# A change to a kernel

A Trainium2 kernel in raw Bass. Each change is traced through the code before it is run; then its result is given, and at the end why.

## The inputs

From the reference program:

~~~python
D_MODEL = 1024
BATCH = 1
SEQ = 1024
DEPTH = 1
DEC_BATCH = 8
DEC_SEQ = 8
PAST_LEN = 8192
PAGE_SIZE = 128
N_BRANCH = 4
W_BR = D_MODEL // 2
POOL_WINDOWS = (2, 4, 8, 16)
N_POOL_GROUPS = 4
POOL_GW = W_BR // N_POOL_GROUPS
POOL_PREV = max(POOL_WINDOWS) - 1
SCONV_K = 3
CCONV_K = 31
CHUNK = 128
N_SGU_GROUPS = 4
SGU_GW = W_BR // N_SGU_GROUPS
N_MEM = 256
N_XHEADS = 4
XHEAD_DIM = D_MODEL // N_XHEADS
D_FF = 4 * D_MODEL
EPS = 1e-6
SPLIT_POINTS = (W_BR, 2 * W_BR, 3 * W_BR, 4 * W_BR, 6 * W_BR, 8 * W_BR)
PROJ_W = 8 * W_BR + N_BRANCH * D_MODEL
kernel_name = 'gated_parallel_pool_conv_sgu_conformer_decoder_step'
~~~

The reference program's inputs, by name, type and shape:

~~~text
x_prompt: float32 [1, 1024, 1024]
x_sample: float32 [8, 8, 1024]
state_pool: float32 [1, 8, 15, 512]
state_sconv: float32 [1, 8, 2, 512]
state_cconv: float32 [1, 8, 30, 512]
cache_mem_k: float32 [1, 8, 256, 4, 256]
cache_mem_v: float32 [1, 8, 256, 4, 256]
mem_prompt: float32 [1, 256, 1024]
norm_mix_g: float32 [1, 1024]
w_in: float32 [1, 1024, 8192]
pool_w: float32 [1, 4, 128, 128]
pool_scale: float32 [1, 512]
sconv_w: float32 [1, 3, 512]
sgu_ln_g: float32 [1, 512]
sgu_ln_b: float32 [1, 512]
sgu_w: float32 [1, 4, 128, 128]
sgu_b: float32 [1, 4, 128]
cconv_w: float32 [1, 31, 512]
cconv_b: float32 [1, 512]
cconv_ln_g: float32 [1, 512]
cconv_ln_b: float32 [1, 512]
w_branch: float32 [1, 4, 512, 1024]
b_gate: float32 [1, 4, 1024]
w_mix_out: float32 [1, 1024, 1024]
norm_x_g: float32 [1, 1024]
norm_mem_g: float32 [1, 1024]
w_xq: float32 [1, 1024, 1024]
w_xk: float32 [1, 1024, 1024]
w_xv: float32 [1, 1024, 1024]
w_xo: float32 [1, 1024, 1024]
norm_ffn_g: float32 [1, 1024]
w_ff1: float32 [1, 1024, 4096]
w_ff2: float32 [1, 4096, 1024]
norm_f_g: float32 [1024]
~~~

## The kernel

This version passes the check below. Parts that the changes do not touch are left out, as marked.

~~~python
from contextlib import ExitStack
import concourse.bass as bass
from concourse import mybir
F32 = mybir.dt.float32
F32R = mybir.dt.float32r
ALU = mybir.AluOpType
ACT = mybir.ActivationFunctionType
AX_X = mybir.AxisListType.X
P = 128
D_MODEL = 1024
SEQ = 1024
DEC_B, DEC_L = 8, 8
N_SAMPLE = DEC_B * DEC_L
T = SEQ + N_SAMPLE
W_BR = 512
KT = D_MODEL // P
CT = W_BR // P
N_MEM = 256
MT = N_MEM // P
HEADS = 4
# ... lines 21 to 24 left out
SCONV_K, CCONV_K = 3, 31
TOK_TILES = [(i * P, min(P, T - i * P)) for i in range(9)]
# ... lines 27 to 38 left out
PHASE1 = ([("D", 0), ("D", 1)] + [("CV", g) for g in range(4)] +
# ... lines 40 to 42 left out
S_CU = len(PHASE1)
S_A = S_CU + 12
S_B = S_A + 4
S_GATE = S_B + 12
S_MIX = S_GATE + 48
S_Q = S_MIX + 8
S_XO = S_Q + 8
# ... lines 50 to 70 left out
AUX = {name: n for n, name in enumerate(AUX_ORDER)}
RING_XT, RING_C, RING_A, RING_B, RING_D = 0, 9, 13, 17, 21
RING_OF = {2: RING_C, 0: RING_A, 1: RING_B, 3: RING_D}
Y_PARTS = [(0, 5 * P), (5 * P, 6 * P), (6 * P, 8 * P)]
# ... lines 75 to 82 stand in the diff
    def link(self, ins):
        self.n += 1
        ins.then_inc(self.sem, 1)
        self.eng.wait_ge(self.sem, self.n)
# ... lines 87 to 90 left out
def _build(nc, a, o, scratch, ctx):
# ... lines 92 to 94 left out
    def S(name):
        return ctx.enter_context(nc.semaphore(name))
# ... lines 97 to 101 left out
    w_raw = at("w_raw", [P, 2, 1024], o_w)
    w_hi = at("w_hi", [P, 2, 1024], o_w + 8192, F32R)
    w_lo = at("w_lo", [P, 2, 1024], o_w + 16384, F32R)
# ... lines 105 to 138 left out
    v_tok = at("v_tok", [P, 9, W_BR], oV)
# ... lines 140 to 155 left out
    ln_g = at("ln_g", [P, W_BR], o_t)
    ln_b = at("ln_b", [P, W_BR], o_t + 2048)
# ... lines 158 to 161 left out
    bn_mv = small[:, 72:90].rearrange("p (t s) -> p t s", t=9)
    v_rstd = small[:, 91:100]
# ... lines 164 to 214 left out
    ready = [S("acc0_ready"), S("acc1_ready")]
    drained = [S("acc0_drained"), S("acc1_drained")]
    aux_ready, aux_drained = S("aux_ready"), S("aux_drained")
    w_in_dram = [S("w_raw0"), S("w_raw1")]
    w_hi_done, w_split, w_begun = S("w_hi_done"), S("w_split"), S("w_begun")
    act_step, dve_step, pool_step = S("act_step"), S("dve_step"), S("pool_step")
    ident_ready, ones_ready, zeros_ready = S("ident_ready"), S("ones_ready"), S("zeros_ready")
    x_in = [S(f"x_in{i}") for i in range(4)]
    setup_in, maps_in, vec_in, bd_in, ws_masked = (S("setup_in"), S("maps_in"), S("vec_in"), S("bd_in"),
                                                    S("ws_masked"))
# ... lines 225 to 230 left out
    v_var, v_std, v_norm = S("v_var"), S("v_std"), S("v_norm")
# ... lines 232 to 275 left out
    def hsplit(t):
        if t < 9:
            t0, tw = TOK_TILES[t]
# ... lines 279 to 294 left out
    block = ctx.enter_context(nc.Block())
    @block.sync
    def _(sp):
        def slab(z, src, i=None, per=0, kts=KT):
            if i is not None or z >= 2:
                sp.wait_ge(w_split, 2 * (z - 1) if i is None else i * (2 * per) + 2 * (z - 1))
            dst = w_raw[:, z % 2, :].rearrange("p (k n) -> p k n", k=kts)
            sp.dma_start(dst, src).then_inc(w_in_dram[z % 2], 16)
        def load_x(n, t):
            if n >= 4:
                m = n - 4
                if m < 11:
                    sp.wait_ge(xn_ready, m + 1)
                else:
                    sp.wait_ge(aux_ready, AUX[f"x{m - 11}"] + 1)
            sp.dma_start(xring[0:x_height(t), n % 4, :], x_rows(t)).then_inc(x_in[n % 4], 16)
        for n in range(4):
            load_x(n, n)
        def load(dst, src, sem=setup_in):
            sp.dma_start(dst, src, allow_slow_non_contiguous=True).then_inc(sem, 16)
        def first_slab(z):
            kind, j = PHASE1[z]
# ... lines 317 to 340 left out
        for ct in range(CT):
            slab(S_CU + 3 * ct, w_in[:, :, (IN_CU + ct) * P:(IN_CU + ct + 1) * P])
            for j in range(2):
                g, q = ct // 2, 2 * (ct % 2) + j
                slab(S_CU + 3 * ct + 1 + j, w_sq["w_xv"][:, 2 * q:2 * q + 2, W_BR * g:W_BR * g + W_BR], kts=2)
        for ct in range(CT):
            slab(S_A + ct, w_in[:, :, (IN_A + ct) * P:(IN_A + ct + 1) * P])
        for ct in range(CT):
            for j, col in enumerate((IN_BH, IN_BC, IN_BB)):
                slab(S_B + 3 * ct + j, w_in[:, :, (col + ct) * P:(col + ct + 1) * P])
        def gate_slabs(q, k, i=None, step=0):
            for j, (what, mm) in enumerate((("g", 0), ("g", 1), ("p", 0), ("g", 2), ("g", 3), ("p", 2))):
                z = S_GATE + 12 * q + 6 * step + j
                col = (4 * step + mm) * P + ((IN_G + 8 * k) * P if what == "g" else 0)
                if i is not None:
                    col = sp.snap(i * 4 * P + col)
                if what == "g":
                    slab(z, w_in[:, :, bass.ds(col, P)], i, 6)
                else:
                    slab(z, w_branch[k][:, :, bass.ds(col, 2 * P)], i, 6, kts=CT)
        for q, k in enumerate(BRANCHES):
            if k == 0:
                for step in range(2):
                    gate_slabs(q, k, step=step)
            else:
                with sp.Fori(0, 2) as i:
                    gate_slabs(q, k, i)
        def square(z0, w, m0, m1):
            with sp.Fori(0, (m1 - m0) // 2) as i:
                for j in range(2):
                    col = sp.snap(i * 2 * P + (m0 + j) * P)
# ... lines 372 to 374 left out
        sp.wait_ge(ready[n % 2], n // 2 + 1)
# ... lines 376 to 388 left out
        sp.wait_ge(kv_stored, 8 * 16)
        for n in range(4):
            if n < 3:
                sp.wait_ge(xs_used, n + 1)
            else:
                sp.wait_ge(ready[(N_Q + 7) % 2], (N_Q + 7) // 2 + 1)
            kv_load(n)
        square(S_XO, w_sq["w_xo"], 0, 2)
        for n in (5, 4, *range(6, 18)):
            if n == 4:
                sp.wait_ge(pv_ready, 16)
            elif n == 5:
                sp.wait_ge(at_vl, 1)
            elif n < 14:
                sp.wait_ge(ks_t, n - 5)
            else:
                sp.wait_ge(so_ready, n - 13)
# ... lines 406 to 413 left out
        sp.wait_ge(ready[n % 2], n // 2 + 1)
        sp.dma_start(gf[:, :], a["norm_f_g"].unsqueeze(0).broadcast_to([P, D_MODEL])).then_inc(gf_in, 16)
        square(S_FF + 56, w_ff2[3], 2, 8)
        for t, (t0, tw) in enumerate(TOK_TILES):
            sp.wait_ge(y_ready, t + 1)
            dst = o["y_prompt"][0][t0:t0 + tw, :] if t < 8 else o["y_sample"].rearrange("b l d -> (b l) d")
            sp.dma_start(dst, y_tok[0:tw, t, :]).then_inc(y_out[t % 4], 16)
        for j in range(4):
            sp.wait_ge(y_out[j], 16 * len(range(j, 9, 4)))
    @block.gpsimd
    def _(pool):
# ... lines 425 to 429 left out
        chain.link(nc.gpsimd.memset(bd_raw[:, :, :], 0.0))
# ... lines 431 to 435 left out
        def split(z, i=None):
            pool.wait_ge(w_in_dram[z % 2], 16 * (z // 2 + 1) if i is None else i * 16 + 16 * (z // 2 + 1))
            if i is not None:
                pool.wait_ge(w_begun, i * 2 + z)
            for half in range(2):
                cols = slice(512 * half, 512 * half + 512)
                nc.gpsimd.tensor_tensor(w_hi[:, z % 2, cols], w_raw[:, z % 2, cols],
                                        ones[:, 0:1].broadcast_to([P, 512]), ALU.mult).then_inc(w_hi_done, 1)
                count = 2 * z + half + 1
                pool.wait_ge(w_hi_done, count if i is None else i * 4 + count)
                nc.gpsimd.tensor_tensor(w_lo[:, z % 2, cols], w_raw[:, z % 2, cols],
                                        w_hi[:, z % 2, cols].bitcast(F32), ALU.subtract).then_inc(w_split, 1)
        split(0)
        pool.wait_ge(bd_in, 16 * DEC_B)
        pool.wait_ge(setup_in, SETUP)
        nc.gpsimd.affine_select(out=ws_raw[:, :, :], in_=ws_raw[:, :, :], compare_op=ALU.is_ge, fill=0.0, base=0,
                                pattern=[[0, HEADS], [-1, P]], channel_multiplier=1).then_inc(ws_masked, 1)
        nc.gpsimd.affine_select(out=bd_raw[:, :, :], in_=bd_raw[:, :, :], compare_op=ALU.is_ge, fill=0.0, base=0,
                                pattern=[[0, HEADS], [-1, N_SAMPLE]], channel_multiplier=1).then_inc(ws_masked, 1)
        for t in range(11):
            pool.wait_ge(hhi_done, t + 1)
            pool.wait_ge(*scaled_tile(t))
            hi, lo = hsplit(t)
            fb = fbuf[:, t % 2, 0:KT * x_height(t)].rearrange("p (k n) -> p k n", k=KT)
# ... lines 460 to 468 stand in the diff
                                ALU.mult).then_inc(at_vh, 1)
        pool.wait_ge(at_vh, 1)
        nc.gpsimd.tensor_tensor(flat(v_lo[:, :, :]), kvring[:, 1, :], flat(v_hi[:, :, :]).bitcast(F32),
                                ALU.subtract).then_inc(at_vl, 1)
# ... lines 473 to 478 left out
        with pool.Fori(0, (S_END - S_XO) // 2) as i:
            for j in range(2):
                split(S_XO + j, i)
    @block.tensor
    def _(pe):
        tr = nc.tensor.transpose
        mmul = nc.tensor.matmul
        def take(n, i=None, per=0):
            if i is None:
                if n >= 2:
                    pe.wait_ge(drained[n % 2], n // 2)
            else:
                pe.wait_ge(drained[n % 2], i * (per // 2) + n // 2)
# ... lines 492 to 494 left out
        def terms(slot, ofs, r_hi, r_lo):
            wh, wl = w_hi[:, slot, ofs:ofs + P], w_lo[:, slot, ofs:ofs + P]
            return ((wh, r_hi), (wh, r_lo), (wl, r_hi))
        def wait_half(z, half, i=None, per_z=0):
            count = 2 * z + half + 1
            pe.wait_ge(w_split, count if i is None else i * (2 * per_z) + count)
        def product(n, z, r_hi, r_lo, i=None, per_n=0, per_z=0, kts=KT, ofs=None, wait_slab=True, arrive=None,
                    between=None, signal=True, used=None):
            take(n, i, per_n)
            acc = pset(n)
            first = wait_slab
            for kt in range(kts):
                if wait_slab and kt in (0, kts // 2):
                    wait_half(z, int(kt > 0), i, per_z)
                if arrive is not None:
                    pe.wait_ge(arrive[0], arrive[1] + kt + 1)
                o0 = kt * P if ofs is None else ofs(kt)
                for e, (w, r) in enumerate(terms(z % 2, o0, r_hi, r_lo)):
                    for c, (c0, cw) in enumerate(CHUNKS):
                        mm = mmul(acc[:, c, 0:cw], w, r[:, kt, c0:c0 + cw],
                                  start=(kt == 0 and e == 0), stop=(kt == kts - 1 and e == 2))
                        if first:
                            mm.then_inc(w_begun, 1)
# ... lines 518 to 532 left out
        def product_chunk(n, z, c, r_hi, r_lo, between=None, kts=range(KT), free=False):
# ... lines 534 to 536 left out
            for kt in kts:
                if c == 0 and kt in (0, KT // 2):
                    wait_half(z, int(kt > 0))
                for e, (w, r) in enumerate(terms(z % 2, kt * P, r_hi, r_lo)):
                    mm = mmul(pset(n)[:, c, 0:cw], w, r[:, kt, c0:c0 + cw],
                              start=(kt == 0 and e == 0), stop=(kt == KT - 1 and e == 2))
                    if c == 0 and kt == 0 and e == 0:
                        mm.then_inc(w_begun, 1)
# ... lines 545 to 547 left out
        def square_sum(name, n, count):
            take_aux(name)
            pe.wait_ge(sumsq, count)
# ... lines 551 to 557 left out
        def kv_group(name, z, quarter):
# ... lines 559 to 561 left out
            for kk in range(2):
                wait_half(z, kk)
                kt = 2 * quarter + kk
                for e, (m, w) in enumerate(((mem_hi, w_hi), (mem_lo, w_hi), (mem_hi, w_lo))):
                    for mt in range(MT):
# ... lines 567 to 569 left out
                        if kk == 0 and e == 0 and mt == 0:
                            mm.then_inc(w_begun, 1)
# ... lines 572 to 593 left out
        def tails(name, head, count):
            take_aux(name)
            pe.wait_ge(tails_ready, count)
# ... lines 597 to 632 left out
        def first_chunk(c, half=None):
# ... lines 634 to 667 left out
        for z, (kind, j) in enumerate(PHASE1):
# ... lines 669 to 698 left out
        for ct in range(CT):
# ... lines 700 to 842 left out
        product_chunk(N_XO, S_XO, 2, mv_hi, mv_lo).then_inc(ready[N_XO % 2], 1)
# ... lines 844 to 874 left out
        def last_rows(G):
            pe.wait_ge(last_added, G + 1)
            for t in Y_GROUPS[G]:
                t0, tw = TOK_TILES[t]
# ... lines 879 to 891 left out
    def _(act):
        chain = Chain(act, act_step)
        def copy(out, in_, **kw):
            return nc.scalar.activation(out, in_, ACT.Copy, **kw)
        def wait_ready(n, i=None, per=0):
            act.wait_ge(ready[n % 2], n // 2 + 1 if i is None else i * (per // 2) + n // 2 + 1)
        def drain(n, out, func=ACT.Copy, **kw):
            wait_ready(n)
            for s, d in zip(pspans(n), spans(out)):
                ins = nc.scalar.activation(d, s, func, **kw)
# ... lines 902 to 907 stand in the diff
        vectors = [(vec_raw[row:row + a[name].shape[1], :], a[name][0])
                   for name, row in (("cconv_w", VA_CCW), ("sconv_w", VA_SCW))]
# ... lines 910 to 924 left out
        def token_root(t):
            h = x_height(t)
            act.wait_ge(var_done, t + 1)
            nc.scalar.activation(ss[0:h, t:t + 1], ss[0:h, t:t + 1], ACT.Sqrt).then_inc(std_done, 1)
        def token_hi(t):
            act.wait_ge(*scaled_tile(t))
            hi, lo = hsplit(t)
            copy(hi, fbuf[:, t % 2, 0:KT * x_height(t)].rearrange("p (k n) -> p k n", k=KT)).then_inc(hhi_done, 1)
        act.wait_ge(zeros_ready, 1)
        for s_ in range(9 + 3):
# ... lines 935 to 943 left out
            if s_ == 2:
# ... lines 945 to 948 left out
                copy(vec_b[:, :].rearrange("p (r c) -> p r c", c=CT), tables[:, VA_N:nv, :]).then_inc(aux_drained, 1)
            if s_ == 6:
                act.wait_ge(aux_ready, AUX["ws"] + 1)
                copy(flat(ws_t[:, :, :]), PS[:, 2, :])
                copy(flat(bd_t[:, :, :]), PS[0:N_SAMPLE, 5, 0:HEADS * N_SAMPLE]).then_inc(aux_drained, 1)
            if s_ == 8:
                act.wait_ge(aux_ready, AUX["pl"] + 1)
                copy(flat(st_pool[:, :, :]), PS[:, 2, 0:CT * 120])
                copy(flat(st_sc[:, :, :]), PS[:, 5, 0:CT * 16]).then_inc(aux_drained, 1)
# ... lines 958 to 971 left out
        def x_out(t):
            act.wait_ge(aux_ready, AUX[f"x{t}"] + 1)
            ring_free(t)
            t0, tw = TOK_TILES[t]
            copy(oring[:, t % 2, 0:KT * tw], flat(PS[:, 6:8, :])[:, 0:KT * tw]).then_inc(aux_drained, 1)
            act.wait_ge(aux_drained, AUX[f"x{t}"] + 1)
            act.dma_start(xt_dram[:, :, t0:t0 + tw].rearrange("k p t -> p k t"),
                          oring[:, t % 2, 0:KT * tw].rearrange("p (k t) -> p k t", k=KT)).then_inc(outs[t % 2], 16)
        def v_rows(g):
# ... lines 981 to 984 left out
            copy(v_tok[0:N_SAMPLE, 8, g * P:(g + 1) * P], PS[0:N_SAMPLE, 6, 0:P]).then_inc(aux_drained, 1)
        def store_ring(k, dst, ready_sem, count):
            act.wait_ge(ready_sem, count)
            act.dma_start(dst, oring[:, k % 2, :]).then_inc(outs[k % 2], 16)
        def store_rows(aux_name, stage, head, new, out_prompt, out_sample):
            act.wait_ge(aux_ready, AUX[aux_name] + 1)
            copy(stage[:, 0, :], PS[0:N_SAMPLE, 6, :])
            copy(stage[0:head, 1, :], PS[0:head, 7, :]).then_inc(aux_drained, 1)
# ... lines 993 to 997 left out
        def kv_rows(which, g):
# ... lines 999 to 1003 left out
            copy(flat(kv_out[:, :, :]), flat(PS[:, 6:8, :])).then_inc(aux_drained, 1)
            act.wait_ge(aux_drained, AUX[name] + 1)
            out = o["mem_k_prompt" if which == 0 else "mem_v_prompt"][0, 0].rearrange("m h d -> m (h d)")
# ... lines 1007 to 1013 stand in the diff
                    act.wait_ge(drained[n % 2], n // 2 + 1)
# ... lines 1015 to 1017 left out
                drain(N_OF["D", j], tmp[2][:, :], ACT.Sigmoid)
                if j == 0:
# ... lines 1020 to 1028 stand in the diff
                    x_out(3)
                else:
                    v_rows(j - 1)
                    for t in {1: (4, 5), 2: (6,), 3: (7,)}[j]:
                        x_out(t)
                drain(N_OF["CV", j], vring[:, j % 2, :], ACT.Gelu_apprx_tanh)
# ... lines 1035 to 1045 stand in the diff
            if g >= 1:
# ... lines 1047 to 1052 stand in the diff
            n = N_A_IN[g]
            if g >= 2:
# ... lines 1055 to 1059 left out
            copy(eheads(e, POOL_H), st_pool[:, g, :].rearrange("p (b l) -> p b l", b=DEC_B))
            for s, d in zip(ppieces(n), epieces(e, POOL_H)):
# ... lines 1062 to 1067 stand in the diff
                extend(g + 1)
            else:
                drain(N_B_H[0], b_h[:, :])
            ring_free(RING_A + g)
# ... lines 1072 to 1077 stand in the diff
            if i is None:
                if u >= 1:
# ... lines 1080 to 1086 left out
        def stage_hi(u, i=None):
            q, ct = u // 4, u % 4
            if i is None:
                act.wait_ge(stage_in, 16 * (u + 1))
                copy(br_hi[q % 2][:, ct, :], stage_of(q)).then_inc(br_hi_done, 1)
            else:
                act.wait_ge(stage_in, i * 32 + 16 * (u + 1))
                copy(flat(br_hi[q % 2][:, bass.ds(i * 2 + ct, 1), :]), stage_of(q)).then_inc(br_hi_done, 1)
        for ct in range(CT):
# ... lines 1096 to 1108 stand in the diff
                    if c >= 2:
                        act.wait_ge(dn_acc, c - 1)
                    nc.scalar.activation(tmp[2 if c == 0 else 0][:, :], slots_d[:, c, 0:T],
                                         ACT.Square).then_inc(dn_sq, 1)
            if ct == 2:
                act.wait_ge(dn_var, 1)
                nc.scalar.activation(tmp[2][:, :], tmp[2][:, :], ACT.Sqrt).then_inc(dn_std, 1)
        store_ring(RING_B + 3, br_dram[1, 3], ring_full, CT)
        for ct in range(CT):
# ... lines 1118 to 1152 left out
        def residual_tiles(ph, n0):
            with act.Fori(0, 4) as i:
                for j in range(2):
# ... lines 1156 to 1161 left out
                    copy(flat(xs_hi[:, bass.ds(i * 2 + j, 1), :]), tmp[1][:, :]).then_inc(xs_hi_done, 1)
        def root(ph):
            act.wait_ge(r_var, ph + 1)
            nc.scalar.activation(tmp[0][:, :], tmp[0][:, :], ACT.Sqrt).then_inc(r_std, 1)
        residual_tiles(0, N_MIX)
        root(0)
        def query_hi(m, n, i=None):
            act.wait_ge(drained[n % 2], n // 2 + 1 if i is None else i + (n // 2 + 1))
            dst = mv_hi[:, m, :] if i is None else flat(mv_hi[:, bass.ds(i * 2 + m, 1), :])
            copy(dst, tmp[1 + m % 2][:, :]).then_inc(mv_hi_done, 1)
# ... lines 1172 to 1177 left out
        for g in range(4):
            act.wait_ge(at_t, g + 1)
            copy(flat(kt_hi[:, 2 * g:2 * g + 2, :]), PS[:, K_BANKS[g], :]).then_inc(at_kh, 1)
# ... lines 1181 to 1183 left out
        for v in range(32 + 7):
# ... lines 1185 to 1191 left out
            if 1 <= v <= 32:
                u = v - 1
                act.wait_ge(rs_ready, u + 1)
                copy(probs[:, u % 4, :], probs[:, u % 4, :], scale=sm[:, 12 + u % 4:13 + u % 4]).then_inc(p_ready, 1)
            if v - 3 in ATTEND:
                G, dt = ATTEND[v - 3]
                h, t0 = G // 2, 512 * (G % 2)
                act.wait_ge(pv_ready, 2 * G + dt + 1)
                copy(mv_hi[:, 2 * h + dt, t0:t0 + 512], PS[:, 6 + dt, :]).then_inc(o_hi, 1)
# ... lines 1201 to 1208 left out
        for b in range(DEC_B):
# ... lines 1210 to 1212 left out
            copy(flat(kt_s[:, b % 2, 0:4, :]), flat(PS[:, 0:2, :])).then_inc(ks_a, 1)
# ... lines 1214 to 1219 left out
        copy(p_s[:, :].rearrange("p (h d) -> p h d", h=HEADS), PS[0:N_SAMPLE, 4:8, 0:HEAD_DIM]).then_inc(so_copied, 1)
        act.wait_ge(so_t, 1)
        copy(mv_hi[:, :, SEQ:T], PS[:, 3, :].rearrange("p (k t) -> p k t", k=KT)).then_inc(so_hi, 1)
        residual_tiles(1, N_XO)
        root(1)
        def hidden(m, n, count, i=None):
            act.wait_ge(drained[n % 2], n // 2 + 1 if i is None else i + (n // 2 + 1))
            act.wait_ge(hid_ready, count if i is None else i * 2 + count)
            nc.scalar.activation(tmp[2][:, :], tmp[1][:, :], ACT.Square).then_inc(relu_done, 1)
            act.wait_ge(relu_done, count + 1 if i is None else i * 2 + (count + 1))
            dst = mv_hi[:, m, :] if i is None else flat(mv_hi[:, bass.ds(i * 2 + m, 1), :])
            copy(dst, tmp[2][:, :]).then_inc(hid_hi, 1)
# ... lines 1232 to 1241 left out
        def y_squares(part, tiles):
            f0, f1 = Y_PARTS[part]
            for t in tiles:
                tw, k = TOK_TILES[t][1], 9 * part + t
                if k >= 2:
                    act.wait_ge(fs_sq, k - 1)
                nc.scalar.activation(junk[0:tw, k % 2, f0:f1], y_tok[0:tw, t, f0:f1], ACT.Square,
                                     accum_out=fst[0:tw, part, t:t + 1]).then_inc(fs_sq, 1)
        for m in range(KT - 1):
# ... lines 1251 to 1254 left out
            copy(y_tok[0:N_SAMPLE, 8, m * P:(m + 1) * P], PS[0:N_SAMPLE, 6, 0:P]).then_inc(aux_drained, 1)
# ... lines 1256 to 1260 left out
        for G, tiles in enumerate(Y_GROUPS):
# ... lines 1262 to 1273 left out
            nc.scalar.activation(f, f, ACT.Sqrt).then_inc(fs_std, 1)
    @block.vector
    def _(dve):
        chain = Chain(dve, dve_step)
        link = chain.link
        v = nc.vector
        taps = [0]
        def wait_ready(n, i=None, per=0):
            dve.wait_ge(ready[n % 2], n // 2 + 1 if i is None else i * (per // 2) + n // 2 + 1)
# ... lines 1283 to 1288 left out
        def token_scaled(t):
# ... lines 1290 to 1298 left out
            v.tensor_tensor(fbuf[:, t % 2, 0:KT * h].rearrange("p (k n) -> p k n", k=KT),
                            tile_psum(t)[:, 0:KT * h].rearrange("p (k n) -> p k n", k=KT),
                            gain, ALU.mult).then_inc(scaled_tile(t)[0], 1)
        def token_normalised(t):
# ... lines 1303 to 1307 left out
            v.tensor_scalar(xn[0:h, t % 2, :], xring[0:h, t % 4, :], ss[0:h, t:t + 1], None,
                            ALU.mult).then_inc(xn_ready, 1)
        for s_ in range(11 + 2):
            if s_ < 11:
                h = x_height(s_)
                dve.wait_ge(sq_done, s_ + 1)
                v.tensor_scalar(ss[0:h, s_:s_ + 1], ss[0:h, s_:s_ + 1], 1.0 / D_MODEL, EPS, ALU.mult,
                                ALU.add).then_inc(var_done, 1)
# ... lines 1316 to 1322 left out
        for ct in range(CT):
            ins = v.memset(slots_d[:, ct + 1, 0:CCONV_H], 0.0)
        link(ins)
        def conv_taps(count):
            for _ in range(count):
                ct, j = taps[0] // CCONV_K, taps[0] % CCONV_K
                taps[0] += 1
                acc, ext = slots_d[:, ct, 0:T], slots_d[:, ct + 1, :]
                w = va(VA_CCW + j, ct)
                pairs = ((acc[:, 0:SEQ], ext[:, j:j + SEQ]),
                         (acc[:, SEQ:T].rearrange("p (b l) -> p b l", b=DEC_B), eseq(ext, CCONV_H, j)))
                for dst, src in pairs:
                    if j == 0:
                        ins = v.tensor_scalar(dst, src, w, va(VA_CCB, ct), ALU.mult, ALU.add)
                    else:
                        ins = v.scalar_tensor_tensor(out=dst, in0=src, scalar=w, in1=dst, op0=ALU.mult, op1=ALU.add)
                if j == CCONV_K - 1:
                    ins.then_inc(conv_done, 1)
# ... lines 1341 to 1350 stand in the diff
            dve.wait_ge(drained[n_b % 2], n_b // 2 + 1)
            ext = slots_d[:, ct + 1, :]
            for s, g, d in zip(ppieces(n), pieces(tmp[2]), epieces(ext, CCONV_H)):
                ins = v.tensor_tensor(d, s, g, ALU.mult)
            ins.then_inc(drained[n % 2], 1)
# ... lines 1356 to 1361 stand in the diff
                link(ins)
                for t, (t0, tw) in enumerate(TOK_TILES):
                    ins = v.bn_aggr(bn_mv[0:tw, t, :], bn[0:tw, t, :])
                link(ins)
                v.tensor_scalar(v_rstd.unsqueeze(2), bn_mv[:, :, 1:2], EPS, None, ALU.add).then_inc(v_var, 1)
# ... lines 1367 to 1384 stand in the diff
            acc, dst = flat(pset(n)), oring[:, k % 2, :]
            v.tensor_tensor(dst[:, 0:SEQ].rearrange("p (n t) -> p n t", n=8),
                            acc[:, 0:SEQ].rearrange("p (n t) -> p n t", n=8),
                            bias_s[:, g, :].unsqueeze(1).broadcast_to([P, 8, P]), ALU.add)
            v.tensor_tensor(dst[:, SEQ:T].rearrange("p (n t) -> p n t", n=DEC_B),
                            acc[:, SEQ:T].rearrange("p (n t) -> p n t", n=DEC_B),
                            bias_s[:, g, 0:DEC_L].unsqueeze(1).broadcast_to([P, DEC_B, DEC_L]),
# ... lines 1392 to 1398 stand in the diff
        dve.wait_ge(state_out, 16 * (2 + 9 + 1))
        for j in range(2):
            ins = v.memset(ext_a[:, j, 0:POOL_H], 0.0)
        link(ins)
        for g in range(CT):
# ... lines 1404 to 1408 left out
            for lv in range(g + 1):
# ... lines 1410 to 1412 left out
                link(v.tensor_tensor(dst[:, lo:EXT_A], src[:, lo:EXT_A], src[:, lo - s:EXT_A - s], ALU.add))
# ... lines 1414 to 1420 left out
            for dst, sm_, x_ in pairs:
                ins = v.scalar_tensor_tensor(out=dst, in0=sm_, scalar=1.0 / w, in1=x_, op0=ALU.mult,
                                             op1=ALU.subtract)
            link(ins)
# ... lines 1425 to 1430 stand in the diff
            if i is None:
                dve.wait_ge(br_hi_done, u + 1)
# ... lines 1433 to 1437 left out
            v.tensor_tensor(lo, stage_of(q), hi.bitcast(F32), ALU.subtract).then_inc(br_lo_done, 1)
        conv_taps(TAPS_B[0])
        dve.wait_ge(aux_ready, AUX["tail_a"] + 1)
# ... lines 1441 to 1446 stand in the diff
            for s, g, d in zip(ppieces(n_c), pieces(b_h), epieces(ext_b, SCONV_H)):
                ins = v.tensor_tensor(d, s, g, ALU.mult)
# ... lines 1449 to 1454 stand in the diff
                for dst, src in ((acc[:, 0:SEQ], ext_b[:, j:j + SEQ]),
                                 (acc[:, SEQ:T].rearrange("p (b l) -> p b l", b=DEC_B), eseq(ext_b, SCONV_H, j))):
                    if j == 0:
                        ins = v.tensor_scalar(dst, src, w, None, ALU.mult)
                    else:
                        ins = v.scalar_tensor_tensor(out=dst, in0=src, scalar=w, in1=dst, op0=ALU.mult, op1=ALU.add)
                link(ins)
            if ct == 0:
                conv_taps(TAPS_B[1])
                for c in range(1, CT):
                    ins = v.tensor_tensor(tmp[2][:, :], slots_d[:, 0, 0:T] if c == 1 else tmp[2][:, :],
                                          slots_d[:, c, 0:T], ALU.add)
# ... lines 1467 to 1490 left out
            for s, x_, d in zip(pspans(nb_), spans(acc), spans(oring[:, k % 2, :])):
                ins = v.tensor_tensor(d, s, x_, ALU.mult)
# ... lines 1493 to 1496 left out
            if ct == 2:
                dve.wait_ge(dn_std, 1)
# ... lines 1499 to 1511 stand in the diff
        dve.sem_inc(gated, 1)
        for q in range(4):
            with dve.Fori(0, 2) as i:
                for mm_ in range(4):
# ... lines 1516 to 1521 left out
                    for s, d in zip(pspans(n), spans(g_t)):
                        ins = v.tensor_tensor(d, s, d, ALU.mult)
# ... lines 1524 to 1528 left out
                    else:
                        v.tensor_tensor(m_t, m_t, g_t[:, :], ALU.add).then_inc(gated, 1)
                    if q < 3 and j == 1:
                        stage_lo(4 * (q + 1) + mm_ // 2, i)
                    if q == 3:
                        dve.wait_ge(mv_hi_done, i * 4 + (mm_ + 1))
                        v.tensor_tensor(flat(mv_lo[:, bass.ds(i * 4 + mm_, 1), :]), m_t,
                                        flat(mv_hi[:, bass.ds(i * 4 + mm_, 1), :]).bitcast(F32),
                                        ALU.subtract).then_inc(mv_lo_done, 1)
        def residual_tiles(ph, n0, row):
# ... lines 1539 to 1541 left out
            with dve.Fori(0, 4) as i:
                for j in range(2):
# ... lines 1544 to 1551 left out
                    v.tensor_scalar(tmp[1][:, :], x_f, vec_b[:, bass.ds(i * 2 + (4 * row + j), 1)], None,
                                    ALU.mult).then_inc(scaled, 1)
                    dve.wait_ge(res_sq, i * 2 + (8 * ph + j + 1))
                    v.tensor_tensor(tmp[0][:, :], tmp[0][:, :], tmp[2][:, :], ALU.add).then_inc(sumsq, 1)
# ... lines 1556 to 1558 left out
                    v.tensor_tensor(flat(xs_lo[:, bass.ds(i * 2 + j, 1), :]), tmp[1][:, :],
                                    flat(xs_hi[:, bass.ds(i * 2 + j, 1), :]).bitcast(F32),
                                    ALU.subtract).then_inc(xs_lo_done, 1)
        def inverse_rms(ph, n):
            dve.wait_ge(aux_ready, AUX[f"sum{ph}"] + 1)
            v.tensor_scalar(tmp[0][:, 0:SEQ], flat(PS[:, 6:8, :]), 1.0 / D_MODEL, EPS, ALU.mult,
                            ALU.add).then_inc(aux_drained, 1)
            wait_ready(n)
            dve.wait_ge(aux_drained, AUX[f"sum{ph}"] + 1)
            v.tensor_scalar(tmp[0][:, SEQ:T], pset(n)[:, 2, CW:CW + N_SAMPLE], 1.0 / D_MODEL, EPS, ALU.mult,
                            ALU.add).then_inc(r_var, 1)
# ... lines 1570 to 1576 left out
        def query(m, n, count, i=None):
# ... lines 1578 to 1584 left out
            dve.wait_ge(mv_hi_done, count + 1 if i is None else i * 2 + (count + 1))
            hi = mv_hi[:, m, :] if i is None else flat(mv_hi[:, bass.ds(i * 2 + m, 1), :])
            lo = mv_lo[:, m, :] if i is None else flat(mv_lo[:, bass.ds(i * 2 + m, 1), :])
            v.tensor_tensor(lo, t_[:, :], hi.bitcast(F32), ALU.subtract).then_inc(mv_lo_done, 1)
# ... lines 1589 to 1593 left out
        for g in range(4):
            dve.wait_ge(at_kh, g + 1)
            v.tensor_tensor(flat(kt_lo[:, 2 * g:2 * g + 2, :]), PS[:, K_BANKS[g], :],
                            flat(kt_hi[:, 2 * g:2 * g + 2, :]).bitcast(F32), ALU.subtract).then_inc(at_kl, 1)
        scale = HEAD_DIM ** -0.5
        def row_max(u):
# ... lines 1600 to 1602 left out
            v.tensor_scalar(sm[:, 4 + k:5 + k], sm[:, k:k + 1], -scale, None, ALU.mult).then_inc(mx_ready, 1)
        def masked_query(b):
# ... lines 1605 to 1609 left out
            v.tensor_tensor(q3[:, :, DEC_L * b:DEC_L * (b + 1)], mv_hi[:, :, s0:s0 + DEC_L].bitcast(F32),
                            mv_lo[:, :, s0:s0 + DEC_L].bitcast(F32), ALU.add).then_inc(qm_ready, 1)
        row_max(0)
        for w_ in range(32 + 8):
# ... lines 1614 to 1623 left out
            if w_ - 4 in ATTEND:
                G, dt = ATTEND[w_ - 4]
                h, t0 = G // 2, 512 * (G % 2)
                dve.wait_ge(o_hi, 2 * G + dt + 1)
                v.tensor_tensor(mv_lo[:, 2 * h + dt, t0:t0 + 512], PS[:, 6 + dt, :],
                                mv_hi[:, 2 * h + dt, t0:t0 + 512].bitcast(F32), ALU.subtract).then_inc(o_lo, 1)
            if 3 <= w_ <= 34:
# ... lines 1631 to 1633 left out
                v.tensor_tensor(pt_lo[G % 2][:, :, c0:c0 + P],
                                PS[:, 4 + u % 2, 0:2 * P].rearrange("p (m t) -> p m t", m=2),
                                pt_hi[G % 2][:, :, c0:c0 + P].bitcast(F32), ALU.subtract).then_inc(pt_lo_done, 1)
# ... lines 1637 to 1646 left out
        v.tensor_scalar(sm[0:n64, 20:24], sm[0:n64, 16:20], -scale, None, ALU.mult).then_inc(sm_mx, 1)
        dve.wait_ge(sm_e, HEADS)
# ... lines 1649 to 1661 left out
        v.tensor_tensor(mv_lo[:, :, SEQ:T], PS[:, 3, :].rearrange("p (k t) -> p k t", k=KT),
                        mv_hi[:, :, SEQ:T].bitcast(F32), ALU.subtract).then_inc(so_lo, 1)
        residual_tiles(1, N_XO, VB_FFN)
        inverse_rms(1, N_FF)
        def hidden(m, n, count, i=None):
# ... lines 1667 to 1671 left out
            dve.wait_ge(hid_hi, count + 1 if i is None else i * 2 + (count + 1))
# ... lines 1673 to 1715 left out
        def y_scaled(G):
            for t in Y_GROUPS[G]:
                tw = TOK_TILES[t][1]
# ... lines 1719 to 1767 left out
~~~

## The check

Each version is built for the chip and then run in the instruction-level simulator with its race detector on. The run must end, and the outputs must be finite and agree with the reference within bounds. A version can fail by a data race, a semaphore race, a deadlock, NaN or inf, wrong values, a read of memory that it has not written, or a refusal by the build. The simulator fills memory that was never written with NaN and refuses most reads of bytes that still belong to an earlier tile. The race detector takes semaphore waits and drains, with what follows from them, as order. Queue order serves between TensorE's matmuls and transposes, except in the row-tile case below; on another engine it does not order a compute instruction's write after an earlier compute instruction's read, whatever the distance. It also counts as data races, when nothing orders them, two engines on one PSUM bank and 32-partition quadrant, reads included; two matmuls from different row tiles of one tiling mode into one bank and quadrant; and two Pool instructions in which different Q7 cores both read or both write the same 16 partitions, the cores being counted from each operand's start partition. A wait on an engine's compute instruction covers its earlier compute instructions. Most reads of SBUF or PSUM bytes last written under another tensor's name are refused, padding included.

## Change 1, to the kernel above

~~~diff
--- before.py
+++ after.py
@@ -75,8 +75,12 @@
 Y_GROUPS = [[0, 1], [2, 3, 4], [5, 6, 7, 8]]
 ATTEND = {min(4 * G + 6 + 2 * dt, 34 + dt): (G, dt) for G in range(8) for dt in range(2)}
 K_BANKS = [6, 7, 4, 5]
-TAPS_D, TAPS_CU, TAPS_A, TAPS_B = [31, 10, 11, 11], [10, 10, 10, 10], [5, 4, 0, 0], [12, 0, 0]
-assert sum(TAPS_D + TAPS_CU + TAPS_A + TAPS_B) == CT * CCONV_K
+Z_LANES = 3
+TAPS_D = {3: 7, 4: 7, 5: 7, 6: 5, 7: 5, 14: 7, 16: 3, 18: 8, 21: 3}
+TAPS_CU = [(2, 7)] * HEADS
+TAPS_A = [6, 5, 4, 3]
+TAPS_B = [8, 10]
+assert sum(TAPS_D.values()) + sum(sum(t) for t in TAPS_CU) + sum(TAPS_A + TAPS_B) == CT * CCONV_K
 class Chain:
     def __init__(self, eng, sem):
         self.eng, self.sem, self.n = eng, sem, 0
@@ -460,9 +464,12 @@
             nc.gpsimd.tensor_tensor(lo, fb, hi.bitcast(F32), ALU.subtract).then_inc(hlo_done, 1)
             if t == 8:
                 split(1)
-        with pool.Fori(0, S_XO // 2 - 1) as i:
+        for z in range(2, Z_LANES):
+            pool.wait_ge(w_begun, z)
+            split(z)
+        with pool.Fori(0, (S_XO - S_GATE) // 2) as i:
             for j in range(2):
-                split(2 + j, i)
+                split(S_GATE + j, i)
         pool.wait_ge(kv_in[1], 16)
         pool.wait_ge(ready[(N_Q + 7) % 2], (N_Q + 7) // 2 + 1)
         nc.gpsimd.tensor_tensor(flat(v_hi[:, :, :]), kvring[:, 1, :], ones[:, 0:1].broadcast_to([P, MT * D_MODEL]),
@@ -902,6 +909,12 @@
             ins.then_inc(drained[n % 2], 1)
         def load(dst, src, sem):
             act.dma_start(dst, src, allow_slow_non_contiguous=True).then_inc(sem, 16)
+        def slab_hi(z):
+            if not Z_LANES <= z < S_GATE:
+                return
+            act.wait_ge(w_in_dram[z % 2], 16 * (z // 2 + 1))
+            act.wait_ge(w_begun, z)
+            copy(w_hi[:, z % 2, :], w_raw[:, z % 2, :]).then_inc(w_hi_done, 2)
         def ring_free(k):
             if k >= 2:
                 act.wait_ge(outs[k % 2], 16 * (k // 2))
@@ -1007,7 +1020,11 @@
             for dst in (out, kv_dram[which]):
                 act.dma_start(dst[:, g * W_BR:(g + 1) * W_BR].rearrange("(m p) c -> p m c", p=P),
                               kv_out[:, :, :]).then_inc(kv_stored, 16)
-        for kind, j in PHASE1:
+        for z, (kind, j) in enumerate(PHASE1):
+            slab_hi(z + 1)
+            if kind == "D" and j == 4:
+                act.wait_ge(v_var, 1)
+                nc.scalar.activation(v_rstd, v_rstd, ACT.Sqrt).then_inc(v_std, 1)
             if kind == "D" and j % 2 == 0:
                 if j > 0:
                     n = N_OF["D", j - 1]
@@ -1020,9 +1037,6 @@
                     memory_hi_and_states()
                     x_out(0)
                     x_out(1)
-                if j == 2:
-                    act.wait_ge(v_var, 1)
-                    nc.scalar.activation(v_rstd, v_rstd, ACT.Sqrt).then_inc(v_std, 1)
             if kind == "CV":
                 if j == 0:
                     x_out(2)
@@ -1035,11 +1049,16 @@
             if kind == "K" and j % 4 == 3:
                 kv_rows(0, j // 4)
         for g in range(HEADS):
+            z = S_CU + 3 * g
+            slab_hi(z + 1)
             if g >= 2:
                 act.wait_ge(sgu_out, g - 1)
             drain(N_CU + 2 * g, vring[:, g % 2, :], ACT.Gelu_apprx_tanh)
             if g == 0:
                 store_rows("tail_d", tail_d, CCONV_H, DEC_L, o["new_cconv_prompt"], o["new_cconv_sample"])
+            slab_hi(z + 2)
+            slab_hi(z + 3)
+            if g == 0:
                 act.wait_ge(v_norm, 9)
                 act.dma_start(o["sgu_v_sample"][0].rearrange("b l w -> (b l) w"),
                               v_tok[0:N_SAMPLE, 8, :]).then_inc(state_out, 16)
@@ -1047,6 +1066,7 @@
                 store_ring(RING_C + g - 1, br_dram[2, g - 1], sgu_out, g)
             if g % 2 == 1:
                 kv_rows(1, g // 2)
+        slab_hi(S_A + 1)
         act.wait_ge(kv_stored, 8 * 16)
         act.wait_ge(state_out, 16 * (2 + 9 + 1))
         def extend(g):
@@ -1062,6 +1082,7 @@
                 ins = copy(d, s)
             ins.then_inc(drained[n % 2], 1)
         extend(0)
+        slab_hi(S_A + 2)
         store_ring(RING_C + 3, br_dram[2, 3], sgu_out, 4)
         for g in range(CT):
             if g + 1 < CT:
@@ -1072,6 +1093,7 @@
             n = N_A_MAP[g]
             drain(n, oring[:, (RING_A + g) % 2, :], scale=va(VA_PSC, g))
             store_ring(RING_A + g, br_dram[0, g], drained[n % 2], n // 2 + 1)
+            slab_hi(S_A + 3 + g)
         def stage_load(u, i=None):
             q, ct = u // 4, u % 4
             k = BRANCHES[q]
@@ -1096,13 +1118,16 @@
             if ct == 0:
                 store_rows("tail_a", tail_a, POOL_H, DEC_L, o["new_pool_prompt"], o["new_pool_sample"])
             else:
+                slab_hi(S_B + 3 * ct + 1)
                 n = N_B_C[ct - 1]
                 act.wait_ge(drained[n % 2], n // 2 + 1)
                 drain(N_B_H[ct], b_h[:, :])
+                slab_hi(S_B + 3 * ct + 2)
             stage_load(ct)
             stage_hi(ct)
             if ct >= 1:
                 store_ring(RING_B + ct - 1, br_dram[1, ct - 1], ring_full, ct)
+            slab_hi(S_B + 3 * ct + 3)
             if ct == 1:
                 act.wait_ge(dn_mean, 1)
                 for c in range(CT):
@@ -1341,10 +1366,24 @@
                     dve.wait_ge(conv_done, ct + 1)
                 else:
                     link(ins)
+        def slab_lo(z):
+            if not Z_LANES <= z < S_GATE:
+                return
+            dve.wait_ge(w_hi_done, 2 * z + 2)
+            v.tensor_tensor(w_lo[:, z % 2, :], w_raw[:, z % 2, :], w_hi[:, z % 2, :].bitcast(F32),
+                            ALU.subtract).then_inc(w_split, 2)
+            conv_taps(TAPS_D.get(z, 0))
         def keep_tails(ext, head, ct):
             v.tensor_copy(tailbuf[:, ct, 0:head], ext[:, SEQ:SEQ + head])
             v.tensor_copy(tailbuf[:, ct, CCONV_H:].rearrange("p (b l) -> p b l", b=DEC_B),
                           eseq(ext, head, head)).then_inc(tails_ready, 1)
+        def v_normalised(t0):
+            for t in range(t0, t0 + 3):
+                tw = TOK_TILES[t][1]
+                vt = v_tok[0:tw, t, :]
+                link(v.tensor_scalar(vt, vt, bn_mv[0:tw, t, 0:1], v_rstd[0:tw, t:t + 1], ALU.subtract, ALU.mult))
+                link(v.tensor_tensor(vt, vt, ln_g[0:tw, :], ALU.mult))
+                v.tensor_tensor(vt, vt, ln_b[0:tw, :], ALU.add).then_inc(v_norm, 1)
         for ct in range(CT):
             n, n_b = N_OF["D", 2 * ct + 1], N_OF["D", 2 * ct]
             wait_ready(n)
@@ -1356,6 +1395,7 @@
             dve.wait_ge(drained[n % 2], n // 2 + 1)
             keep_tails(ext, CCONV_H, ct)
             if ct == 1:
+                slab_lo(11)
                 dve.wait_ge(aux_drained, AUX["v3b"] + 1)
                 for t, (t0, tw) in enumerate(TOK_TILES):
                     ins = v.bn_stats(bn[0:tw, t, :], v_tok[0:tw, t, :])
@@ -1367,18 +1407,34 @@
                 dve.wait_ge(v_std, 1)
                 link(v.reciprocal(v_rstd, v_rstd))
                 dve.wait_ge(late_in, 32)
-            if ct >= 1:
-                for t in range(3 * ct - 3, 3 * ct):
-                    tw = TOK_TILES[t][1]
-                    vt = v_tok[0:tw, t, :]
-                    link(v.tensor_scalar(vt, vt, bn_mv[0:tw, t, 0:1], v_rstd[0:tw, t:t + 1], ALU.subtract, ALU.mult))
-                    link(v.tensor_tensor(vt, vt, ln_g[0:tw, :], ALU.mult))
-                    v.tensor_tensor(vt, vt, ln_b[0:tw, :], ALU.add).then_inc(v_norm, 1)
-            conv_taps(TAPS_D[ct])
+                slab_lo(12)
+            if ct == 0:
+                for z in range(3, 11):
+                    slab_lo(z)
+            if ct == 1:
+                v_normalised(0)
+                slab_lo(13)
+                slab_lo(14)
+            if ct == 2:
+                slab_lo(15)
+                v_normalised(3)
+                for z in range(16, 19):
+                    slab_lo(z)
+            if ct == 3:
+                slab_lo(19)
+                slab_lo(20)
+                v_normalised(6)
+                slab_lo(21)
         dve.wait_ge(maps_in, 32)
         for g in range(HEADS):
             n = N_CU + 2 * g + 1
             k = RING_C + g
+            z = S_CU + 3 * g
+            if g >= 1:
+                slab_lo(z + 1)
+            slab_lo(z + 2)
+            conv_taps(TAPS_CU[g][0])
+            slab_lo(z + 3)
             wait_ready(n)
             dve.wait_ge(drained[(n - 1) % 2], (n - 1) // 2 + 1)
             dve.wait_ge(outs[k % 2], 16 * (k // 2))
@@ -1392,7 +1448,8 @@
                             ALU.add).then_inc(drained[n % 2], 1)
             dve.wait_ge(drained[n % 2], n // 2 + 1)
             v.tensor_tensor(dst, dst, vring[:, g % 2, :], ALU.mult).then_inc(sgu_out, 1)
-            conv_taps(TAPS_CU[g])
+            conv_taps(TAPS_CU[g][1])
+        slab_lo(S_A + 1)
         dve.wait_ge(aux_drained, AUX["V1"] + 1)
         dve.wait_ge(aux_drained, AUX["tail_d"] + 1)
         dve.wait_ge(kv_stored, 8 * 16)
@@ -1425,6 +1482,7 @@
             link(v.tensor_tensor(pooled[:, 0:w - 1], src[:, POOL_H:POOL_H + w - 1], inv_cnt[:, 0:w - 1], ALU.mult))
             v.tensor_tensor(pooled[:, 0:w - 1], pooled[:, 0:w - 1], e[:, POOL_H:POOL_H + w - 1],
                             ALU.subtract).then_inc(pool_in_ready, 1)
+            slab_lo(S_A + 2 + g)
             conv_taps(TAPS_A[g])
         def stage_lo(u, i=None):
             q, ct = u // 4, u % 4
@@ -1441,6 +1499,7 @@
         link(v.memset(ext_b[:, 0:SCONV_H], 0.0))
         for ct in range(CT):
             nh, n_c, nb_ = N_B_H[ct], N_B_C[ct], N_B_B[ct]
+            slab_lo(S_B + 3 * ct + 2)
             wait_ready(n_c)
             dve.wait_ge(drained[nh % 2], nh // 2 + 1)
             v.tensor_copy(eheads(ext_b, SCONV_H), st_sc[:, ct, :].rearrange("p (b l) -> p b l", b=DEC_B))
@@ -1449,6 +1508,7 @@
             ins.then_inc(drained[n_c % 2], 1)
             dve.wait_ge(drained[n_c % 2], n_c // 2 + 1)
             keep_tails(ext_b, SCONV_H, ct)
+            slab_lo(S_B + 3 * ct + 3)
             acc = vring[:, 0, :]
             for j in range(SCONV_K):
                 w = va(VA_SCW + j, ct)
@@ -1499,13 +1559,12 @@
                 link(v.reciprocal(tmp[2][:, :], tmp[2][:, :]))
                 for c in range(CT):
                     v.tensor_tensor(slots_d[:, c, 0:T], slots_d[:, c, 0:T], tmp[2][:, :], ALU.mult).then_inc(dn_y, 1)
-            if ct == 0:
-                conv_taps(TAPS_B[2])
             if ct == 1:
                 for c in range(1, CT):
                     dve.wait_ge(dn_sq, c + 1)
                     v.tensor_tensor(tmp[2][:, :], tmp[2][:, :], tmp[0][:, :], ALU.add).then_inc(dn_acc, 1)
                     dve.wait_ge(dn_acc, c)
+            slab_lo(S_B + 3 * ct + 4)
         assert taps[0] == CT * CCONV_K
         for j in range(2):
             dve.wait_ge(outs[j], 16 * len(range(j, 25, 2)))
~~~

### Trace

1. The hunks, in order.
- Constants: `Z_LANES = 3`; new `TAPS_D`, `TAPS_CU`, `TAPS_A`, `TAPS_B`, and the assertion.
- Pool: `split(2)` behind `w_begun` >= 2, then the loop starts at `S_GATE`.
- ACT: new `slab_hi`, which copies w_raw to w_hi and adds 2 to `w_hi_done`. It is called through PHASE1, CU, A and B. The `v_std` root moves to D4.
- DVE: new `slab_lo`, which writes w_lo and adds 2 to `w_split`. It is called through D, CU, A and B. `v_normalised` is factored out and the taps are redistributed.

2. Tap count. TAPS_D is 7+7+7+5+5+7+3+8+3 = 52, CU is 4 × 9 = 36, A is 18, B is 18. The total is 124 = 4 × 31, so the assertions hold. Taps at z=3..7 make 31, all of conv 0, after ext 0 (slot 1) was written. z=14 starts conv 1 after D3 wrote slot 2. z=16, 18 and 21 bring conv 1 to 21 taps, and CU ends it and advances conv 2 to 26. No tap reads an ext before its D iteration.

3. Slab coverage. PHASE1 is partly left out. D 0..7, CV 0..3 and K 0..7 (two `kv_rows(0, ...)` groups of four) suggest 20 entries. That gives S_CU=20, S_A=32, S_B=36, S_GATE=48.
- `slab_hi`: PHASE1 gives 3..20; CU g=0 gives 21, 22, 23 and g=3 gives 30, 31, 32; then 33, 34; A gives 35..38; B ct=0 gives 39, ct=1 gives 40, 41, 42, ct=2 gives 43, 44, 45, and ct=3 gives 46, 47 and a skipped 48.
- `slab_lo`: D gives 3..21; CU g=0 gives 22, 23, g=1 gives 24, 25, 26, and g=3 gives 30, 31, 32; then 33; A gives 34..37; B gives 38, 39, 40, then 41..43, 44..46, 47, with 48 and 49 skipped.
Each of 3..47 occurs once on both lanes, in order.

4. Operands. The ACT copy goes fp32 SBUF to F32R SBUF, one input. The DVE subtract takes w_raw and `w_hi.bitcast(F32)`, both starting at partition 0, so the two-quadrant hazard of VectorE does not arise. Both engines may access SBUF. All operands are [128, 1024].

5. Steady state at z=10. ACT waits for `w_in_dram[0]` >= 96 and `w_begun` >= 10. The latter means slab 9's first matmul has completed. The Trainium skill's TensorE page says matmuls complete in program order, so slab 8's matmuls, the last readers of slot 0, are finished. DVE waits for `w_hi_done` >= 22, which is 6 from Pool plus 16 from ACT for z=3..10. It then writes w_lo slot 0, and `w_split` reaches 22. SP's slab 12 needs `w_split` >= 22. This closes in numbers and in order.

6. Hand-over to Pool at 48. Does Pool's first increment mix with DVE's? Pool waits for `w_begun` >= 48, which is slab 47's first matmul. That matmul waited for `w_split` >= 95. DVE moves from 94 to 96 in one step after `w_hi_done` >= 96, so both lanes have finished. Pool's next wait is `w_hi_done` >= 97. The loop terms i*16, i*4 and i*2 match two slabs per trip, and (112-48)/2 = 32 trips reach S_XO. The hand-over is closed by the two-at-once increment.

7. Hand-over from Pool at 2 to ACT at 3. Pool's `split(2)` works by halves:
- hi half 0 brings `w_hi_done` to 5, waits for 5, lo half 0 brings `w_split` to 5;
- hi half 1 brings `w_hi_done` to 6, waits for 6, lo half 1 brings `w_split` to 6.
Is hi half 1 ordered before ACT's first `.then_inc(w_hi_done, 2)`? ACT's waits in `slab_hi(3)` are `w_in_dram[1]` >= 32 and `w_begun` >= 3. The load of slab 3 waits only for `w_split` >= 2*(3-1) = 4, that is, slab 1. `w_begun` = 3 comes from slab 2's first matmul at kt=0. In `product` that matmul is preceded by `wait_half(2, 0)`, `w_split` >= 5; `wait_half(2, 1)` stands at kt=4. Both waits can pass while Pool has yet to complete hi half 1.

8. Consequence on `w_hi_done`. With the value at 5, ACT's copy can raise it to 7. Pool's `pool.wait_ge(w_hi_done, 6)` is then met by ACT's increment instead of Pool's own hi half 1. Pool's lo half 1 reads `w_hi[:, 0, 512:1024]`, which its own previous instruction writes. Two engines' unordered increments can meet one wait.

9. The same question on `w_split`. DVE's `slab_lo(3)` waits for `w_hi_done` >= 8, which needs Pool's 6 and ACT's 2. That covers hi half 1 but not lo half 1. DVE may add 2 while `w_split` is 5, giving 7. Then PE's `wait_half(2, 1)` for 6 passes, and so does SP's `slab(4)` wait for `w_split` >= 6. The first lets PE read w_lo slot 0's upper half, the second overwrites w_raw slot 0 while Pool still reads it.

10. Does another printed chain order these? DVE reaches `slab_lo(3)` after `wait_ready` of D1 and its own drains; D1 uses slab 1. ACT's earlier iterations drain D0 and serve x_out(0) and x_out(1), whose PE positions are left out. None of the printed waits names Pool's half 1 of slab 2. In time the D1 product is long and Pool probably finishes first, so values may well be right, but elapsed time is no order for the detector.

11. Deadlock check. DVE waits for `v_std` before `slab_lo(12)`, and ACT calls `slab_hi(z+1)` at D4 before that root. This needs D4's slab to be at most 11. PHASE1's middle lines are left out, so this stays open. Both engines otherwise serve slabs in the same order.

12. Moved `v_norm` work. `v_normalised(0)`, (3) and (6) produce 9 increments before `slab_lo(21)`. ACT's `v_norm` >= 9 wait now follows `slab_hi(23)`, whose `w_begun` >= 23 needs slab 22 and hence DVE past 21. It is met.

13. Weighing. The deadlock depends on unseen positions. The hand-over at slab 3 is visible: the waits for 6 on `w_hi_done` and `w_split` can be met by increments of two engines that nothing printed orders. It is an ordering fault on counters before any wrong data appears, so the forecast is a report of a semaphore race. What remains for a pass is an unseen ordering line.

Verdict before the run: it fails with a semaphore race (chance of passing: 24 in 100).

### Result

The version failed with a semaphore race.

~~~text
SemaphoreRace: Activation (I-10734) increments semaphore 108:w_hi_done from 6 to 8 and is not ordered after Pool (I-962)'s wait for it >= 6, which can be met by Pool (I-960) (incremented it to 6) and also by this update: on hardware the wait may pass after either.
~~~

## Trying a fix

Steps 7 and 8 found this: the Activation update from 6 to 8 is `slab_hi(3)`, and Pool's wait for 6 is in `split(2)`'s second half. Step 9's `w_split` race shares the cause. ACT's first copy must wait for Pool's `w_split` 6, which cures both.

~~~diff
--- before.py
+++ after.py
@@ -915,4 +915,6 @@
             act.wait_ge(w_in_dram[z % 2], 16 * (z // 2 + 1))
             act.wait_ge(w_begun, z)
+            if z == Z_LANES:
+                act.wait_ge(w_split, 2 * Z_LANES)
             copy(w_hi[:, z % 2, :], w_raw[:, z % 2, :]).then_inc(w_hi_done, 2)
         def ring_free(k):
~~~

Pool raises `w_split` to 6 only after its wait for `w_hi_done` >= 6, so ACT's update now follows that wait. DVE's first update needs `w_hi_done` 8 and therefore follows Pool's 6 as well. Pool's second half waits for nothing from ACT, so no cycle arises. The `S_GATE` hand-over is already ordered. The left-out position of D4 against `v_std`, and moved work that the first fault may have hidden, remain the risks. Chance of passing: 77 in 100.

The patched version passed the check.

The pass confirms that one ACT wait for `w_split` >= 6 cures the reported race. No run showed step 9's `w_split` race, so that change 1 had it rests on the code, and the patched version was not run on a chip. "must wait" is too strong: a PE wait for 6 before slab 2's first matmul would also do. The patch gives up the overlap of slab 3's copy with Pool's last half.

## Why change 1 failed

The rule is that an increment which a wait for at least a count did not count, and which alone or with others could meet that wait in place of a counted one, must be ordered after that wait, or after the increments that the wait counted. The stated check only names a semaphore race; the message shows the first half of the rule at work, and the second is how the race detector judges order. Before the change, Pool alone raised both counters.

On a chip, the code permits PE to pass `w_split` >= 6 on DVE's 2 before Pool's last half is written. Whether real timing reaches that is not run.

The trace in hindsight. Steps 7 and 8 decided it, and they hold: they name the same wait for 6 and the same ACT increment as the message. Step 9's hazard, `w_split` going from 5 to 7 by DVE, is not reported; the message names one race only. Step 3's 20 entries for PHASE1 and step 7's use of `product` for slab 2 rested on left-out lines. Step 11's deadlock doubt is settled for this check by the pass, because the patch leaves the `v_std` root where the change put it.

To carry over. When work on a cumulative semaphore passes from one engine to another, check each wait on it, by whichever engine, that does not count the new engine's first increment: where that increment, alone or with later ones, could meet the wait in place of a counted one, it must be ordered after the wait, or after the increments which the wait counted. A matmul gated on only the first half of a slab does not give that order.
